# A change to a kernel

A Trainium2 kernel in Tile. Each change is traced through the code before it is run; then its result is given, and at the end why.

## The inputs

From the reference program:

~~~python
D_MODEL = 1024
BATCH = 1
SEQ = 1024
DEPTH = 1
EPS = 1e-6
POOL_WINDOWS = (2, 4, 8, 16)
N_POOL_GROUPS = len(POOL_WINDOWS)
POOL_WIDTH = D_MODEL // 2
POOL_GC = POOL_WIDTH // N_POOL_GROUPS
HEAD_DIM = 64
N_Q_HEADS = (D_MODEL // 2) // HEAD_DIM
N_KV_HEADS = 2
GROUP = N_Q_HEADS // N_KV_HEADS
ATTN_WIDTH = N_Q_HEADS * HEAD_DIM
KV_WIDTH = N_KV_HEADS * HEAD_DIM
WINDOW = 128
BLOCK = 128
NEG_INF = -1e30
ROPE_THETA = 500000.0
ROT_DIM = HEAD_DIM // 4
N_BRANCHES = 2
GATE_WIDTH = N_BRANCHES * D_MODEL
IN_SPLITS = (POOL_WIDTH, POOL_WIDTH + ATTN_WIDTH, POOL_WIDTH + ATTN_WIDTH + KV_WIDTH,
             POOL_WIDTH + ATTN_WIDTH + 2 * KV_WIDTH)
IN_WIDTH = POOL_WIDTH + ATTN_WIDTH + 2 * KV_WIDTH + GATE_WIDTH
D_FF = 4 * D_MODEL
kernel_name = "hybrid_pool_swa_sink_gated_block"
_drawn_inputs = setup_inputs
def setup_inputs(seed: int = 0) -> dict:
    key = jax.random.key(seed)
    ks = jax.random.split(key, 16)
    nrm = jax.random.normal
    f32 = jnp.float32
    def gain(k):
        return 1.0 + 0.1 * nrm(k, (DEPTH, D_MODEL), f32)
    return {
        "x": nrm(ks[0], (BATCH, SEQ, D_MODEL), f32),
        "g_mix_pre": gain(ks[1]),
        "w_in": nrm(ks[2], (DEPTH, D_MODEL, IN_WIDTH), f32) * D_MODEL ** -0.5,
        "b_in": 0.02 * nrm(ks[3], (DEPTH, IN_WIDTH), f32),
        "w_pool": nrm(ks[4], (DEPTH, N_POOL_GROUPS, POOL_GC, POOL_GC), f32) * POOL_GC ** -0.5,
        "pool_scale": 1.0 + 0.1 * nrm(ks[5], (DEPTH, POOL_WIDTH), f32),
        "attn_sinks": 0.5 * nrm(ks[6], (DEPTH, N_Q_HEADS), f32),
        "w_branch_pool": nrm(ks[7], (DEPTH, POOL_WIDTH, D_MODEL), f32) * POOL_WIDTH ** -0.5,
        "w_branch_attn": nrm(ks[8], (DEPTH, ATTN_WIDTH, D_MODEL), f32) * ATTN_WIDTH ** -0.5,
        "w_out": nrm(ks[9], (DEPTH, D_MODEL, D_MODEL), f32) * D_MODEL ** -0.5,
        "g_mix_post": gain(ks[10]),
        "g_mlp_pre": gain(ks[11]),
        "w_up": nrm(ks[12], (DEPTH, D_MODEL, D_FF), f32) * D_MODEL ** -0.5,
        "w_down": nrm(ks[13], (DEPTH, D_FF, D_MODEL), f32) * D_FF ** -0.5,
        "g_mlp_post": gain(ks[14]),
    }
def setup_inputs(seed=0):
    import zlib
    import numpy as np
    out = dict(_drawn_inputs(seed))
    spreads = {}
    factors = {'b_in': 3.3, 'attn_sinks': 8.0}
    for name, (base, spread) in spreads.items():
        noise = np.random.default_rng([zlib.crc32(name.encode()), seed]).standard_normal(out[name].shape)
        drawn = base * np.exp(spread * noise) if base else spread * noise
        out[name] = __import__('jax').numpy.asarray(drawn.astype(out[name].dtype))
    for name, factor in factors.items():
        out[name] = (out[name] * factor).astype(out[name].dtype)
    return out
~~~

## The kernel

This version passes the check below. Parts that the changes do not touch are left out, as marked.

~~~python
import numpy as np
from contextlib import ExitStack
import concourse.bass as bass
import concourse.tile as tile
from concourse import mybir
from concourse._compat import with_exitstack
F32 = mybir.dt.float32
F32R = mybir.dt.float32r
AF = mybir.ActivationFunctionType
ALU = mybir.AluOpType
AX = mybir.AxisListType
P = 128
S = 1024
D = 1024
NT = S // P
NK = D // P
EPS = 1e-6
NEG = -1e30
WINDOWS = (2, 4, 8, 16)
NH = 8
HD = 64
ROT = 16
THETA = 500000.0
F = 4096
NF = F // P
HEAD_ORDER = (0, 4, 1, 5, 2, 6, 3, 7)
PASSES = ((0, 0), (0, 1), (1, 0))
C_ID = 0
C_MASK = C_ID + P
C_COS = C_MASK + 2 * P
C_SIN = C_COS + NT * 8
C_CNT = C_SIN + NT * 8
C_N = C_CNT + 16
V_G = 0
V_BU = V_G + 8
V_BG = V_BU + 4
V_PS = V_BG + 16
V_ONE = V_PS + 4
V_N = V_ONE + 1
@with_exitstack
def block_kernel(ctx: ExitStack, tc, xt, x, consts, vecs, sinks, b_qkv, g_post, g_mlp, g_mlp_post,
# ... lines 42 to 44 left out
    cp = ctx.enter_context(tc.tile_pool(name="cp", bufs=1))
    bcp = ctx.enter_context(tc.tile_pool(name="bcp", bufs=2))
    st = ctx.enter_context(tc.tile_pool(name="st", bufs=3))
    wp = ctx.enter_context(tc.tile_pool(name="wp", bufs=6))
    sp = ctx.enter_context(tc.tile_pool(name="sp", bufs=3))
    psa_pool = tc.tile_pool(name="psa", bufs=1, space=bass.MemoryType.PSUM)
# ... lines 51 to 53 left out
    def nm(s):
        cnt[0] += 1
        return f"{s}_{cnt[0]}"
    def stage(shape):
        return st.tile([P] + shape, F32, tag="st", name=nm("st"))
    def wslot(shape):
        return wp.tile([P] + shape, F32R, tag="wh", name=nm("wh"))
    yp_pool = tc.tile_pool(name="yy", bufs=4, side="right")
    yy = yp_pool.__enter__()
    ga_ = ctx.enter_context(tc.tile_pool(name="ga", bufs=6))
    ap_pool = tc.tile_pool(name="ap", bufs=1)
    ap_ = ap_pool.__enter__()
    def at(tag, bufs, shape, dt=F32):
        return ap_.tile([P] + shape, dt, tag=tag, name=nm(tag), bufs=bufs)
    def bank(tag, shape=None):
        return psum["pool"].tile([P] + (shape or [512]), F32, tag=tag, name=nm(tag), bufs=psum["bufs"][tag])
    def small(n=8, tag="sm"):
        return sp.tile([P, n], F32, tag=tag, name=nm(tag))
    def flat(t):
        return t.rearrange("p a b -> p (a b)")
    def f32(ap):
        return ap.bitcast(F32)
    def split(hi, lo, src, eng=dve, first=None):
        if first is None:
            act.copy(hi, src)
        else:
            first.tensor_copy(hi, src)
        eng.tensor_tensor(lo, src, f32(hi), ALU.subtract)
# ... lines 82 to 84 left out
        ms = small()
# ... lines 86 to 96 left out
    ROOT_D = D ** -0.5
    def rsqrt_sum(out_r, a, b, n=1):
        s = small()
        ms = small()
        if n == 1:
            act.activation(s[:, :1], a, AF.Sqrt, bias=b)
            dve.tensor_tensor(ms[:, :1], a, b, ALU.add)
        else:
            dve.tensor_tensor(ms[:, :n], a, b, ALU.add)
            act.activation(s[:, :n], ms[:, :n], AF.Sqrt)
        r = small()
        dve.reciprocal(r[:, :n], s[:, :n])
        t = small()
        if n == 1:
            dve.scalar_tensor_tensor(t[:, :1], r[:, :1], r[:, :1], ms[:, :1], ALU.mult, ALU.mult)
        else:
            dve.tensor_tensor(t[:, :n], r[:, :n], r[:, :n], ALU.mult)
            dve.tensor_tensor(t[:, :n], t[:, :n], ms[:, :n], ALU.mult)
        dve.tensor_scalar(t[:, :n], t[:, :n], -0.5, 1.5, ALU.mult, ALU.add)
        dve.tensor_tensor(out_r, r[:, :n], t[:, :n], ALU.mult)
    cst = cp.tile([P, C_N], F32, name="cst")
    vec = cp.tile([P, V_N], F32, name="vec")
    snk = cp.tile([P, NH], F32, name="snk")
    nsnk = cp.tile([P, NH], F32, name="nsnk")
    r1 = cp.tile([P, NT], F32, name="r1")
    eps = cp.tile([P, 1], F32, name="eps")
    zeros = cp.tile([P, P], F32R, name="zeros")
# ... lines 124 to 127 left out
    pad = sp.tile([P, 32], F32, name="pad", bufs=1)
# ... lines 129 to 135 left out
    def bcast(src, n):
        t = bcp.tile([P, 1024], F32, tag="bc", name=nm("bc"))
        nc.sync.dma_start(t[:, :n], src.unsqueeze(0).broadcast_to([P, n]))
        return t
    xpool = tc.tile_pool(name="xp", bufs=16, side="right", reuse_waits="tile")
# ... lines 141 to 143 left out
    def mm_q(n, k, bq):
        for j, (xh, h) in enumerate(PASSES):
            pe.matmul(bq, xs_[k][n // 4][:, xh, n % 4 * P:(n % 4 + 1) * P], wq[k][:, h, :],
                      start=k == 0 and j == 0, stop=k == NK - 1 and j == 2)
    def bkv_of(n):
        return bkv[n // 2 * 2][:, n % 2, :] if n < 4 else bkv[n][:, 0, :]
    def mm_kv(n, k, joint=False):
        for j, (xh, h) in enumerate(PASSES):
            pe.matmul(bkv_of(n), xs_[k][n // 4][:, xh, n % 4 * P:(n % 4 + 1) * P],
                      wkv[k // 2][:, h, k % 2, :], start=k == 0 and j == 0 and not (joint and n % 2),
                      stop=k == NK - 1 and j == 2 and not (joint and n % 2 == 0))
# ... lines 155 to 158 left out
    for j in range(8):
        pe.matmul(bz, zeros, zeros.unsqueeze(1).broadcast_to([P, 4, P]), start=j == 0, stop=j == 7)
    def scaled(t, xs, gk, th, a, b):
        src = xs[:, th * 512 + a:th * 512 + b]
        act.activation(t[:, 0, a:b], src, AF.Identity, scale=gk)
        dve.scalar_tensor_tensor(t[:, 1, a:b], src, gk, f32(t[:, 0, a:b]), ALU.mult, ALU.subtract)
    later = []
    ssq = small()
    def square_row(n):
        t = at(*(("qkv", 3) if n % 2 == 0 else ("s4", 4)), [S])
        nc.sync.dma_start(t, x[n])
        act.activation(t, t, AF.Square, accum_out=ssq[:, n:n + 1])
    for k in range(NK):
        xs = at("s4", 4, [S])
# ... lines 173 to 189 left out
        halves_ = [xp.tile([P, 2, 512], F32R, tag="x", name=nm("x")) for _ in range(2)]
        gk = vec[:, V_G + k:V_G + k + 1]
        q = wslot([2, 512]) if k < 6 else ga_.tile([P, 2, 512], F32R, tag="ga", name=nm("wq"))
        if k % 2 == 0:
            wkv.append(ga_.tile([P, 2, 2, 256], F32R, tag="ga", name=nm("wkv")))
# ... lines 195 to 227 left out
    def tf_of(n):
        if n not in tfs:
            tfs[n] = flat(yy.tile([P, 2, 512], F32, tag="y", name=nm("tf"))) if n in (2, 3, 7) else at("qkv", 3, [1024])
        return tfs[n]
    def pre_q(n):
        dve.scalar_tensor_tensor(tf_of(n)[:, :512], bq[n], r1[:, n:n + 1], bq_b[:, :512], ALU.mult, ALU.add)
    def pre_kv(n):
        dve.scalar_tensor_tensor(tf_of(n)[:, 512:768], bkv_of(n), r1[:, n:n + 1], bq_b[:, 512:768], ALU.mult, ALU.add)
    def rotate(n):
# ... lines 237 to 242 left out
        b = sp.tile([P, 10, 2, 8], F32, tag="rb", name=nm("rb"), bufs=1)
# ... lines 244 to 249 left out
    def split_v(src, tag, bufs):
        t = at(tag, bufs, [6, HD], F32R)
        pool.memset(f32(t[:, ::5, :]), 0.0)
        split(t[:, 1::3, :], t[:, 2:4, :], src, pool, pool)
        return flat(t)
# ... lines 255 to 275 left out
    SCALE = HD ** -0.5
    def wide(ap):
        return ap.unsqueeze(1).unsqueeze(1).broadcast_to([P, 2, 2, P])
    def score_all(n):
        for g in range(2):
            score(n, g)
# ... lines 282 to 299 left out
    def score_prev(n, g):
        s4, other = prev.pop((n, g))
        dve.copy_predicated(s4, wide(from_prev), other)
    def softmax_max(n):
        s8 = scores[n].rearrange("p a b k -> p (a b) k")
        nmx, es, den = (sp.tile([P, NH], F32, tag=t, name=nm(t)) for t in ("nmx", "es", "den"))
        dve.tensor_reduce(nmx, s8, AX.X, ALU.max)
        dve.scalar_tensor_tensor(nmx, nmx, -SCALE, nsnk, ALU.mult, ALU.min)
        dve.tensor_tensor(es, snk, nmx, ALU.add)
        soft[n] = s8, nmx, es, den
    def softmax_exp(n, heads):
        s8, nmx, es, den = soft[n]
        if heads[0] == 0:
            act.activation(es, es, AF.Exp)
        for h in heads:
            act.activation(s8[:, h], s8[:, h], AF.Exp, scale=SCALE, bias=nmx[:, h:h + 1], accum_out=den[:, h:h + 1])
    def softmax_scale(n):
        s8, nmx, es, den = soft.pop(n)
        dve.tensor_tensor(den, den, es, ALU.add)
        dve.reciprocal(den, den)
        dve.tensor_tensor(s8, s8, den.unsqueeze(2).broadcast_to([P, NH, P]), ALU.mult)
    probs = {}
    def attend_t(n):
        s8 = scores.pop(n)
        pt = [at("s4", 4, [NH, P], F32R) for _ in range(2)]
        bs = bank("sc", [2, 4, P])
        for kv in range(2):
            for m in range(4):
                pe.transpose(bs[:, kv, m], s8[:, kv, m], ident)
        for kv in range(2):
            split(*(t[:, 4 * kv:4 * kv + 4] for t in pt), bs[:, kv])
        probs[n] = pt, None
    def attend_own(n):
        if n:
            pt = probs[n][0]
            pc = [at("s4", 4, [NH, P], F32R) for _ in range(2)]
            for t, s in zip(pc, pt):
                dve.tensor_tensor(t, f32(s), own_t.unsqueeze(1).broadcast_to([P, NH, P]), ALU.mult)
            probs[n] = pt, pc
    WINDOW = ((HD, 0), (3 * HD, 4 * HD))
    def attend_v(n):
        pt, pc = probs.pop(n)
        yt = yy.tile([P, 2, 512], F32, tag="y", name=nm("yt"))
# ... lines 343 to 352 left out
    rb = bcp.tile([P, 1024], F32, tag="bc", name="rb_all")
    def make_rb():
        row = z_dram[0][0]
        nc.sync.dma_start(row.rearrange("(n p) -> p n", p=P), r1)
        nc.sync.dma_start(rb, row.unsqueeze(0).broadcast_to([P, S]))
    def load_w(src, shape):
        ws = stage(shape)
        nc.sync.dma_start(ws, src)
        hi, lo = wslot(shape), wslot(shape)
        split(hi, lo, ws)
        return hi, lo
    def mm_fm(bs, whi, wlo, rhs, nk):
        for k in range(nk):
            for th in range(2):
                for hl in range(2):
                    pe.matmul(bs[th], whi[:, k, :], rhs(k, hl, th), start=k == 0 and hl == 0, stop=False)
            for th in range(2):
                pe.matmul(bs[th], wlo[:, k, :], rhs(k, 0, th), start=False, stop=k == nk - 1)
    def xr(k, hl, th):
        return xs_[k][th][:, hl, :]
    OPERAND = {1: "B11", 2: "B21", 3: "B22", 4: "T4", 5: "T1", 6: "T2", 7: "T3"}
    class Pairs:
        def __init__(self, src, big, result, close_first, close0, close1):
            self.src, self.big, self.result = src, big, result
            self.close_first, self.close0, self.close1 = close_first, close0, close1
            self.X = {n: [None] * 4 for n in OPERAND.values()}
            self.raw, self.w, self.sums, self.f0, self.b1 = {}, {}, {}, {}, {}
        def load(self, f, t=None):
            t = stage([NK, P]) if t is None else t
            nc.sync.dma_start(t, self.src[f])
            self.raw[f] = t
        def operand(self, p, i):
            r0, r1_ = self.raw[2 * p], self.raw.get(2 * p + 1)
            if i in (5, 6, 3):
                if p not in self.sums:
                    self.sums[p] = ga_.tile([P, 2, 4, P], F32, tag="ga", name=nm("ws"))
                    dve.tensor_tensor(self.sums[p][:, 0], r1_[:, :4], r1_[:, 4:], ALU.add)
                src, s2 = self.sums[p][:, 0], self.sums[p][:, 1]
                if i == 6:
                    dve.tensor_tensor(s2, src, r0[:, :4], ALU.subtract)
                    src = s2
                elif i == 3:
                    src = r0[:, 4:]
                    dve.tensor_tensor(src, src, s2, ALU.subtract)
            elif i == 7:
                src = r0[:, :4]
                dve.tensor_tensor(src, r0[:, :4], r1_[:, :4], ALU.subtract)
            else:
                src = r0[:, :4] if i == 1 else r0[:, 4:] if i == 2 else r1_[:, 4:]
            t = self.big([2, 4, P]) if i in (5, 6, 7) and p else wslot([2, 4, P])
            split(t[:, 0], t[:, 1], src)
            self.w[p, i] = t
        def prepare(self, p):
            self.load(2 * p)
            self.operand(p, 1)
            self.operand(p, 2)
        def mm(self, b, p, i, kts=range(4), after=False):
            w, xo = self.w[p, i], self.X[OPERAND[i]]
            for kt in kts:
                for j, (wh, xh) in enumerate(PASSES):
                    pe.matmul(b, w[:, wh, kt, :], xo[kt][:, xh, :], start=not after and kt == 0 and j == 0,
                              stop=kt == 3 and j == 2, skip_group_check=after)
        def m1(self, p, b, f=None):
            self.b1[p] = b
            self.mm(b, p, 1)
            self.f0[p] = self.result() if f is None else f
            act.copy(self.f0[p][:, 512:], b)
        def m2(self, p):
            b = self.b1.pop(p)
            self.mm(b, p, 2, after=True)
            self.close_first(self.f0[p][:, :512], b)
# ... lines 424 to 452 left out
    def flush(todo):
        while todo:
            todo.pop(0)()
    def ar(shape):
        return ga_.tile([P] + shape, F32R, tag="ga", name=nm("ar"))
    def load_u(gi):
        ws = stage([NK, P])
        nc.sync.dma_start(ws, w_u[gi])
        def parts():
            wu[gi] = wslot([NK, P]), wslot([NK, P])
            split(*wu[gi], ws)
        between[1].append(parts)
    def load_wb(gi):
        ws = stage([D])
        nc.sync.dma_start(ws, w_bp[gi])
        def parts():
            hi, lo = wb[gi] = wslot([D]), wslot([D])
            sc = vec[:, V_PS + gi:V_PS + gi + 1]
            act.activation(hi, ws, AF.Identity, scale=sc)
            dve.scalar_tensor_tensor(lo, ws, sc, f32(hi), ALU.mult, ALU.subtract)
        between[0].append(parts)
    def u_half(gi, th):
        if th == 0:
            ut[gi] = ga_.tile([P, S], F32, tag="ga", name=nm("u"))
# ... lines 477 to 491 left out
    def wb_mm(gi):
        whi, wlo = wb[gi]
        t = ga_.tile([P, D], F32, tag="ga", name=nm("wt"))
# ... lines 495 to 533 left out
    def fill(t):
        owed[0] += t
        while owed[0] > 0:
            c = next(stream, None)
            if c is None:
                owed[0] = 0.0
                return
            owed[0] -= c
    def pool_in(gi, u, place):
        w = WINDOWS[gi]
        act.activation(u, u, AF.Identity, bias=vec[:, V_BU + gi:V_BU + gi + 1])
        src, step = u, 1
        while step < w:
            t = place()
            dve.tensor_tensor(t[:, step:], src[:, step:], src[:, :S - step], ALU.add)
            dve.tensor_copy(t[:, :step], src[:, :step])
            src, step = t, 2 * step
        dve.scalar_tensor_tensor(u[:, w - 1:], src[:, w - 1:], 1.0 / w, u[:, w - 1:], ALU.mult, ALU.subtract)
        dve.tensor_tensor(src[:, :w - 1], src[:, :w - 1], cst[:, C_CNT:C_CNT + w - 1], ALU.mult)
        dve.tensor_tensor(u[:, :w - 1], src[:, :w - 1], u[:, :w - 1], ALU.subtract)
    def y_place():
        return flat(yy.tile([P, 2, 512], F32, tag="y", name=nm("t")))
    def gate_first(f, b):
        dve.tensor_tensor(f, b, rb[:, :512], ALU.mult)
    def gate_close(m, f):
        act.activation(f, f, AF.Sigmoid, bias=vec[:, V_BG + m:V_BG + m + 1])
        nc.scalar.dma_start(z_dram[m], f)
    def gate_close0(m, f):
        dve.tensor_tensor(f[:, 512:], f[:, 512:], rb[:, 512:], ALU.mult)
        gate_close(m, f)
    def gate_close1(m, f):
        dve.tensor_tensor(f, f, rb, ALU.mult)
        gate_close(m, f)
    def gate_result():
        return flat(yy.tile([P, 2, 512], F32, tag="y", name=nm("z")))
    gt = Pairs(w_g, ar, gate_result, gate_first, gate_close0, gate_close1)
    raw_x = {}
    def load_x(kt, place):
        for k in (kt, 4 + kt):
            t = place()
            nc.sync.dma_start(t, xt[k])
            raw_x.setdefault(kt, []).append(t)
# ... lines 576 to 590 left out
    for kt in range(4):
        for n, (k, th) in (("B11", (kt, 0)), ("B21", (4 + kt, 0)), ("B22", (4 + kt, 1))):
            gt.X[n][kt] = xs_[k][th]
    LOW, HIGH = range(4), range(4, 8)
    with tc.manual_schedule(engines={mybir.EngineType.PE, mybir.EngineType.DVE, mybir.EngineType.Activation}):
# ... lines 596 to 630 left out
        wpt = yy.tile([P, 2, 4, P], F32R, tag="y", name="wpt")
# ... lines 632 to 672 left out
        load_x(1, lambda: ga_.tile([P, S], F32, tag="ga", name=nm("xr")))
        for _ in build_gate(0, lambda: xp.tile([P, 2, 512], F32R, tag="x", name=nm("T"))):
# ... lines 675 to 677 left out
    psum["pool"] = ctx.enter_context(tc.tile_pool(name="ps", bufs=4, space=bass.MemoryType.PSUM,
                                                reuse_waits="tile"))
    psum["bufs"] = {"at": 4, "mm": 4}
    gp_pool = tc.tile_pool(name="gp", bufs=17, reuse_waits="tile")
    gp = gp_pool.__enter__()
    def g32(shape):
        return gp.tile([P] + shape, F32, tag="g", name=nm("g"))
    def gr(shape):
        return gp.tile([P] + shape, F32R, tag="g", name=nm("gr"))
    NG0, NHELD = 8, 6
    def first(p):
        gt.m1(p, bank("mm"), g32([S]) if 2 <= p < NHELD else None)
    def second(p):
        gt.m2(p)
        if p >= NHELD:
            nc.scalar.dma_start(z_dram[2 * p], gt.f0.pop(p))
    def later_builds():
        for kt in (1, 2, 3):
            yield from build_gate(kt, lambda: gr([2, 512]))
    with tc.manual_schedule(engines={mybir.EngineType.PE, mybir.EngineType.DVE, mybir.EngineType.Activation,
# ... lines 698 to 704 left out
        for p in range(NG0):
# ... lines 706 to 718 left out
            if p == 1:
                load_x(3, lambda: ga_.tile([P, S], F32, tag="ga", name=nm("xr")))
# ... lines 721 to 728 left out
    def load_attn():
        for kh in range(2):
            for th in range(2):
                ws, wl = stage([2, 512]), stage([2, 512])
                for kv in range(2):
                    src = y_dram[4 * kv + 2 * kh:4 * kv + 2 * kh + 2, :, th * 512:(th + 1) * 512]
# ... lines 735 to 738 left out
                hi = xp.tile([P, 2, 512], F32R, tag="x", name=nm("yahi"))
                lo = xp.tile([P, 2, 512], F32R, tag="x", name=nm("yalo"))
                split(hi, lo, ws)
                asp[th][kh] = (hi, lo)
    for p in range(8):
# ... lines 744 to 746 left out
        if p > 1:
            gt.load(2 * p)
            gt.load(2 * p + 1, g32([NK, P]) if p > 2 else None)
        for i in (6, 7, 5, 4, 3) if p else (5, 4, 3):
            gt.operand(p, i)
        tag = "at" if p % 2 == 0 else "mm"
        gt.rest(p, gate_result(), bank(tag), bank(tag), bank(tag), then=load_attn if p == 7 else None,
                b4=None if p else bank("mm"))
    def gate_load(m):
        t = g32([S])
        nc.sync.dma_start(t, z_dram[m])
        return t
    def branch(w, rhs, z):
        whi, wlo = load_w(w, [4, P])
        bs = [bank("mm"), bank("mm")]
        mm_fm(bs, whi, wlo, rhs, 4)
        for th in range(2):
            sl = slice(th * 512, (th + 1) * 512)
            dve.tensor_tensor(z[:, sl], z[:, sl], bs[th], ALU.mult)
        return z
    def pool_part(gi):
        u = yy.tile([P, S], F32, tag="y", name=nm("d"))
        nc.sync.dma_start(u, u_dram[gi])
        pool_in(gi, u, y_place)
        hi = xp.tile([P, S], F32R, tag="x", name=nm("yphi"))
        lo = xp.tile([P, S], F32R, tag="x", name=nm("yplo"))
        split(hi, lo, u)
        ysp[gi] = hi, lo
# ... lines 775 to 783 left out
    def parts(hi, lo):
        return hi, lo
    def flip(dst, src):
        act.activation(dst, src, AF.Identity, scale=-1.0)
    def split_half(tile_, src):
        t = tile_([2, 512])
        split(t[:, 0, :], t[:, 1, :], src)
        return t[:, 0, :], t[:, 1, :]
    def merged(m):
        zp = zm[m]
        first, second = zp[:, :512], zp[:, 512:]
        if m < 4:
            if m % 2 == 0:
                s3raw.append(ga_.tile([P, 2, 512], F32, tag="ga", name=nm("s3")))
# ... lines 798 to 806 left out
    def dma_sums(m):
        if 0 <= m - 6 < 4:
            nc.gpsimd.dma_start(zm[m - 2][:, :512], zm[m - 6][:, :512], accum_op=ALU.add)
        if 0 <= m - 5 < 4:
            nc.gpsimd.dma_start(zm[m - 5][:, :512], zm[m - 5][:, 512:], accum_op=ALU.add)
        if 0 <= m - 4 < 4:
            nc.gpsimd.dma_start(zm[m - 4][:, 512:], zm[m][:, 512:], accum_op=ALU.add)
    def wo_rows(c, h, j):
        return w_o[4 * h + 2 * c:4 * h + 2 * c + 2].rearrange("k p n -> p k n")[:, :, 512 * j:512 * j + 512]
    def wo_split(name, c, src, tile_):
        hi, lo = tile_(name + "h"), tile_(name + "l")
        split(hi, lo, flat(src))
        Wm.setdefault(name, [None] * 4)
        for i in range(2):
            Wm[name][2 * c + i] = hi[:, i * 512:(i + 1) * 512], lo[:, i * 512:(i + 1) * 512]
    def wo_raw(name, c, tile_):
        h, j = {"B11": (0, 0), "B12": (0, 1), "B21": (1, 0), "B22": (1, 1)}[name]
        t = tile_([2, 512])
        nc.sync.dma_start(t, wo_rows(c, h, j))
        return t
    def wo_add(t, name, c):
        h, j = {"B11": (0, 0), "B12": (0, 1), "B21": (1, 0), "B22": (1, 1)}[name]
        nc.gpsimd.dma_start(t, wo_rows(c, h, j), accum_op=ALU.add)
    def wo_early(name):
        return yy.tile([P, D], F32R, tag="y", name=nm(name))
    def wraw(shape):
        return wp.tile([P] + shape, F32, tag="wh", name=nm("qr"))
    nc.sync.dma_start(gm, g_mlp.rearrange("(k p) -> p k", p=P))
    gate_of, wraw_of, w_of, bs_of = {}, {}, {}, {}
    def bp_load(m):
        wraw_of[m] = stage([4, P])
        nc.sync.dma_start(wraw_of[m], wbp_dram[m])
    def bp_split(m):
        w_of[m] = wslot([4, P]), wslot([4, P])
        split(*w_of[m], wraw_of.pop(m))
    def bp_mul(m):
        zp = gate_of.pop(m)
        for th in range(2):
            sl = slice(th * 512, (th + 1) * 512)
            dve.tensor_tensor(zp[:, sl], zp[:, sl], bs_of[m][th], ALU.mult)
        dve.tensor_tensor(zp, zp, za[m], ALU.add)
        zm.append(zp)
    b11 = {}
    MANUAL = {mybir.EngineType.PE, mybir.EngineType.DVE, mybir.EngineType.Activation,
              mybir.EngineType.Pool}
    with tc.manual_schedule(engines=MANUAL):
        q1 = [wo_raw("B11", c, wraw) for c in range(2)]
        for c in range(2):
            wo_add(q1[c], "B12", c)
        bp_load(0)
        gate_of[0] = gate_load(0)
        bp_split(0)
        bp_load(1)
        for m in range(8):
# ... lines 861 to 873 left out
            if m in (4, 5):
                b11[m - 4] = wo_raw("B11", m - 4, stage)
            if m in (5, 6):
                wo_split("B11", m - 5, b11[m - 5], wo_early)
    xpool.__exit__(None, None, None)
    xqpool = tc.tile_pool(name="xq", bufs=4, side="right", reuse_waits="tile")
    xq = xqpool.__enter__()
    opool = tc.tile_pool(name="wo", bufs=12, side="right", reuse_waits="tile")
    wo = opool.__enter__()
    def wo_tile(name):
        return wo.tile([P, D], F32R, tag="wo", name=nm(name))
    gpost_b = bcast(g_post, D)
    junk_b = bcp.tile([P, D], F32, tag="bc", name="junk_b")
    b21 = [wo_raw("B21", c, stage) for c in range(2)]
    def mean_sq(src_halves, junk_halves):
        a = small(2, "sq")
        for i in range(2):
            act.activation(junk_halves[i], src_halves[i], AF.Square, scale=ROOT_D, accum_out=a[:, i:i + 1])
        b = small()[:, :1]
        dve.tensor_scalar(b, a[:, 0:1], EPS, None, ALU.add)
        r = small(1, "rr")
        rsqrt_sum(r, a[:, 1:2], b)
        return r
    def halves(t):
        return t[:, :512], t[:, 512:]
    hs = [None] * NT
    ct, sq2 = [None] * NT, [None] * NT
    def wo_mm(bs, a, w, after=False):
        for t in range(4):
            for k in range(4):
                for j, (ah, wh) in enumerate(PASSES):
                    pe.matmul(bs[t], Am[a][k][ah][:, t * P:(t + 1) * P], Wm[w][k][wh],
                              start=not after and k == 0 and j == 0, stop=k == 3 and j == 2, skip_group_check=after)
            yield t
    def out_sq(n, h):
        if sq2[n] is None:
            sq2[n] = sp.tile([P, 2], F32, tag=f"sq2_{n}", name=nm("sq2"), bufs=1)
        act.activation(junk_b[:, :512], ct[n][:, h * 512:(h + 1) * 512], AF.Square, scale=ROOT_D,
                       accum_out=sq2[n][:, h:h + 1])
    def out_post(n):
        t = ct[n]
        last = 1 if n < 4 else 0
        if n >= 4:
            xs = stage([D])
            nc.sync.dma_start(xs, x[n])
        b = small()[:, :1]
        dve.tensor_scalar(b, sq2[n][:, 1 - last:2 - last], EPS, None, ALU.add)
        r = small(1, "rr")
        rsqrt_sum(r, sq2[n][:, last:last + 1], b)
        dve.scalar_tensor_tensor(t, t, r, gpost_b, ALU.mult, ALU.mult)
        if n < 4:
            nc.gpsimd.dma_start(t, x[n], accum_op=ALU.add)
        else:
            dve.tensor_tensor(t, t, xs, ALU.add)
        nc.sync.dma_start(x1_dram[n], t)
    def out_norm(n):
        t = ct[n]
        r = mean_sq(halves(t), halves(junk_b))
        act.activation(t, t, AF.Identity, scale=r)
        hs[n] = t
    raw = [None] * 4
    def tr_block(th, k):
        b = bank("at", [4, P])
        for i in range(4):
            pe.transpose(b[:, i, :], hs[4 * th + i][:, k * P:(k + 1) * P], ident)
        return flat(b)
    def build_first(kt, h):
        if h == 0:
            raw[kt] = g32([2, 512])
        b = tr_block(0, 4 * h + kt)
        t = gr([2, 512])
        g = gm[:, 4 * h + kt:4 * h + kt + 1]
        act.activation(t[:, 0, :], b, AF.Identity, scale=g)
        dve.scalar_tensor_tensor(t[:, 1, :], b, g, f32(t[:, 0, :]), ALU.mult, ALU.subtract)
        act.activation(raw[kt][:, h, :], b, AF.Identity, scale=g)
        X["B21" if h else "B11"][kt] = t
    def tr_second(kt):
        return tr_block(1, kt), tr_block(1, 4 + kt)
    def build_second(kt, b12, b22):
        tmp = ga_.tile([P, 2, 512], F32, tag="ga", name=nm("tt"))
        r11, r21 = raw[kt][:, 0, :], raw[kt][:, 1, :]
        t3, t2 = tmp[:, 0, :], tmp[:, 1, :]
        g1, g2 = gm[:, kt:kt + 1], gm[:, 4 + kt:5 + kt]
        act.activation(t3, b12, AF.Identity, scale=g1)
        dve.scalar_tensor_tensor(r11, b12, g1, r11, ALU.mult, ALU.subtract)
        dve.scalar_tensor_tensor(t2, b22, g2, r11, ALU.mult, ALU.subtract)
        dve.scalar_tensor_tensor(t3, b22, g2, t3, ALU.mult, ALU.subtract)
        dve.tensor_tensor(r21, r21, t2, ALU.subtract)
        for name, src in (("T2", t2), ("T1", r11), ("T3", t3), ("B22", b22), ("T4", r21)):
            if name == "B22":
                t = ar([2, 512])
            else:
                t = (yy.tile([P, 2, 512], F32R, tag="y", name=nm(name)) if kt == 0 else
                     fp.tile([P, 2, 512], F32R, tag="T", name=nm(name)))
            if name == "B22":
                act.activation(t[:, 0, :], src, AF.Identity, scale=g2)
                dve.scalar_tensor_tensor(t[:, 1, :], src, g2, f32(t[:, 0, :]), ALU.mult, ALU.subtract)
            else:
                split(t[:, 0, :], t[:, 1, :], src)
            X[name][kt] = t
    def up_close_first(f, b):
        act.activation(f, b, AF.Relu)
    f_odd = {}
    def up_close0(m, f):
        act.activation(f[:, 512:], f[:, 512:], AF.Relu)
        act.activation(f, f, AF.Square)
        def store():
            g = f_odd.pop(m + 1)
            t = g32([2, 512])
            s4 = (g32([S]) if m < 2 * NF0 else bcp.tile([P, S], F32, tag="bc", name=nm("s4")))[:, :512]
# ... lines 984 to 994 left out
    def flush():
        while stores:
            stores.pop()()
    def up_close1(m, f):
        act.activation(f, f, AF.Relu)
        act.activation(f, f, AF.Square)
        f_odd[m] = f
        nc.scalar.dma_start(f_dram[m // 2][:, 2:4, :], f.rearrange("p (a b) -> p a b", b=512))
    def up_big(shape):
        return xq.tile([P] + shape, F32R, tag="x1", name=nm("wx"))
    up = Pairs(w_up, up_big, lambda: g32([S]), up_close_first, up_close0, up_close1)
    X = up.X
    with tc.manual_schedule(engines=MANUAL):
# ... lines 1008 to 1014 left out
        for t in wo_mm(bm, "A11", "B11"):
            if t == 0:
                wo_split("B21", 0, b21[0], wo_tile)
            elif t == 1:
                dma_sums(8)
                wo_split("B21", 1, b21[1], wo_tile)
            ct[4 + t] = xq.tile([P, D], F32, tag="x1", name=nm("c2"))
            act.copy(ct[4 + t][:, :512], bm[t])
        flip(gpost_b[:, 512:], gpost_b[:, 512:])
        def s12(k):
            hi, lo = gr([D]), gr([D])
            split(hi, lo, zm[k])
            Am["S2"][k] = hi[:, :512], lo[:, :512]
            Am["S1"][k] = hi[:, 512:], lo[:, 512:]
        b22 = [wo_raw("B22", c, stage) for c in range(2)]
        s12(0)
        s12(1)
        up.load(0)
        for t in wo_mm(bm, "A12", "B21", True):
            ct[t] = yy.tile([P, D], F32, tag="y", name=nm("c1"))
            act.copy(ct[t][:, :512], bm[t])
            if t < 2:
                wo_split("Q1", t, q1[t], wo_tile)
                wo_add(q1[t], "B22", t)
            else:
                s12(t)
            if t == 0:
                dma_sums(9)
        for c in range(2):
            wo_split("B22", c, b22[c], wo_tile)
        ba = [bank("at") for _ in range(4)]
        for t in wo_mm(ba, "S1", "Q1"):
            act.copy(ct[4 + t][:, 512:], ba[t])
            Am["A22"][t] = split_half(ar, zm[4 + t][:, 512:])
            if t < 2:
                wo_split("Q2", t, q1[t], wo_tile)
                wo_add(q1[t], "B21", t)
            else:
                for k in (2 * t - 4, 2 * t - 3):
                    Am["S4"][k] = split_half(gr, zm[4 + k][:, :512])
        up.operand(0, 1)
        up.operand(0, 2)
        up.load(2)
        bm = [bank("mm") for _ in range(4)]
        for t in wo_mm(bm, "S2", "Q2"):
            u = ct[4 + t]
            dve.tensor_tensor(u[:, :512], u[:, :512], bm[t], ALU.subtract)
            nc.gpsimd.dma_start(u[:, 512:], u[:, :512], accum_op=ALU.add)
            out_sq(t, 0)
            Am["S3"][t] = split_half(gr, s3raw[t // 2][:, t % 2, :])
            if t > 1:
                wo_split("Q3", t - 2, q3[t - 2], wo_tile)
        for t in wo_mm(ba, "S4", "B22", True):
            dve.tensor_tensor(ct[t][:, 512:], ct[4 + t][:, :512], ba[t], ALU.add)
            out_sq(t, 1)
            if t:
                out_post(t - 1)
            if t > 1:
                wo_split("Q4", t - 2, q1[t - 2], wo_tile)
        out_post(3)
        up.operand(1, 1)
        up.operand(1, 2)
        up.load(4)
        bm = [bank("mm") for _ in range(4)]
        for t in wo_mm(bm, "S3", "Q3"):
            out_norm(t)
            u = ct[4 + t]
            dve.tensor_tensor(u[:, 512:], u[:, 512:], bm[t], ALU.add)
            out_sq(4 + t, 1)
        up.operand(2, 1)
        up.operand(2, 2)
        up.load(6)
        for t in wo_mm(bm, "A22", "Q4", True):
            u = ct[4 + t]
            dve.tensor_tensor(u[:, :512], u[:, :512], bm[t], ALU.add)
            out_sq(4 + t, 0)
            if t:
                out_post(3 + t)
            if t > 1:
                out_norm(2 + t)
            build_first(t, 0)
            build_first(t, 1)
    opool.__exit__(None, None, None)
    fpool = tc.tile_pool(name="fp", bufs=12, side="right", reuse_waits="tile")
    fp = fpool.__enter__()
    NP = NF // 2
    NF0 = 7
    A_OF = {1: 0, 7: 1, 2: 2, 4: 3, 5: 4, 6: 5, 3: 6}
    B_OF = {"B11": (0, 0), "B12": (0, 1), "B21": (1, 0), "B22": (1, 1)}
    NS = NF // 4
# ... lines 1105 to 1107 left out
    def f_block(c, s_):
        return f_rows[s_, c]
    def w_block(name, s_):
        h, dj = B_OF[name]
        return w_rows[s_, h][:, :, dj * 512:(dj + 1) * 512]
    def m1_late(p):
        up.m1(p, bank("mm"), bcp.tile([P, S], F32, tag="bc", name=nm("f0")) if p < 6 else None)
    def first_kt(kt):
        up.mm(b6, 0, 6, (kt,))
        up.mm(b7, 0, 7, (kt,))
    with tc.manual_schedule(engines={mybir.EngineType.PE, mybir.EngineType.DVE, mybir.EngineType.Activation}):
        out_post(NT - 1)
        out_norm(NT - 2)
        up.load(8)
        up.load(10)
        up.m1(0, bank("mm"))
        up.operand(3, 1)
        up.m1(1, bank("mm"))
        up.operand(3, 2)
        out_norm(NT - 1)
        up.m1(2, bank("mm"))
        up.operand(4, 1)
        up.m1(3, bank("mm"))
        up.operand(4, 2)
        up.load(0)
        up.load(1)
        up.load(12)
        tr = tr_second(0)
        build_second(0, *tr)
        up.m2(0)
        up.operand(5, 1)
        tr = tr_second(1)
        up.m2(1)
        up.operand(5, 2)
        build_second(1, *tr)
        m1_late(4)
        tr = tr_second(2)
        up.m2(2)
        up.operand(0, 6)
        up.operand(0, 7)
        m1_late(5)
        tr3 = tr_second(3)
        up.m2(3)
        up.operand(6, 1)
        up.operand(6, 2)
        build_second(2, *tr)
        up.m2(4)
# ... lines 1155 to 1160 left out
        for i in (5, 4, 3):
            up.operand(0, i)
        for kt in range(1, 4):
            first_kt(kt)
    def load_pair(p):
        up.load(2 * p)
        up.load(2 * p + 1, g32([NK, P]))
    load_pair(1)
    up.rest(0, ga_.tile([P, S], F32, tag="ga", name="f1_first"), b6, b7, bank("at"), done=(6, 7),
            b4=bank("mm"))
    for p in range(1, NP):
        first = p < NF0
        for i in (6, 7, 5, 4, 3) if first else (1, 6, 2, 7, 5, 4, 3):
            up.operand(p, i)
        tag = "at" if p % 2 == 0 else "mm"
        if p == NP - 1:
            for s_, (ft, wt) in ((0, (stage([2, 512]), stage([2, 512]))), (1, (stage([2, 512]), g32([2, 512]))),
                                 (2, (g32([2, 512]), g32([2, 512])))):
                nc.sync.dma_start(ft, f_block(A_OF[1], s_))
# ... lines 1180 to 1188 left out
        if not first:
            up.m1(p, bank(tag))
        up.rest(p, g32([S]), bank(tag), bank(tag), bank(tag))
        stores.pop(0)()
    flush()
    gfin_b = bcast(g_mlp_post, D)
# ... lines 1195 to 1198 left out
    rpool = tc.tile_pool(name="rp", bufs=24, side="right", reuse_waits="tile")
    rp = rpool.__enter__()
    dl = ctx.enter_context(tc.tile_pool(name="dl", bufs=16, reuse_waits="tile"))
    def acc4(name):
        return [dl.tile([P, 512], F32, tag="acc", name=nm(name), bufs=16) for _ in range(4)]
    def raw_tile():
        return dl.tile([P, 2, 512], F32, tag="raw", name=nm("raw"), bufs=4)
    sq = sp.tile([P, 2, NT], F32, tag="fsq", name="fsq", bufs=1)
    rr = sp.tile([P, NT], F32, tag="frr", name="frr", bufs=1)
    junk = dl.tile([P, 512], F32, tag="junk", name="junk", bufs=1)
    res, xf = {}, {}
    def resident(name, s_):
        t = rp.tile([P, 2, 512], F32, tag="w", name=nm(name))
        nc.sync.dma_start(t, w_block(name, s_))
        res[name, s_] = t
    def streamed(name, s_):
        t = raw_tile()
        nc.sync.dma_start(t, w_block(name, s_))
        return t
    def operands(i, s_):
# ... lines 1219 to 1246 left out
        if i == PRODUCTS[-1] and s_ >= NS - 2:
            fo, wo_ = ([rp.tile([P, 2, 512], F32R, tag="w", name=nm("hold")) for _ in range(2)] for _ in range(2))
# ... lines 1249 to 1253 left out
        opers[i, s_] = fo, wo_
    def down_mm(i, s_, bs, after, order, last=(NS - 1, 1)):
        for s2, k2, t in order:
            fo, wo_ = opers[i, s2]
            for j, (fh, wh) in enumerate(PASSES):
                pe.matmul(bs[t], fo[fh][:, k2, t * P:(t + 1) * P], wo_[wh][:, k2, :],
                          start=not after and s2 == 0 and k2 == 0 and j == 0,
                          stop=(s2, k2) == last[:2] and j == 2, skip_group_check=after)
    def fin_sq(n, dj, v):
        act.activation(junk, v, AF.Square, scale=ROOT_D, accum_out=sq[:, dj, n:n + 1])
    def fin_gain(dj, o, v):
        dve.tensor_tensor(o, v, gfin_b[:, dj * 512:(dj + 1) * 512], ALU.mult)
    def fin_half(n, dj, v):
        fin_sq(n, dj, v)
        fin_gain(dj, v, v)
    def load_x1(n):
        t = rp.tile([P, 2, 512], F32, tag="w", name=nm("xf"))
        nc.sync.dma_start(flat(t), x1_dram[n])
        xf[n] = t
    def add_eps(ns, dj):
        dve.tensor_scalar(sq[:, dj, ns], sq[:, dj, ns], EPS, None, ALU.add)
    def fin_out(n, hv):
        if n not in xf:
            t = stage([2, 512])
            nc.sync.dma_start(flat(t), x1_dram[n])
            xf[n] = t
        for dj in (1, 0):
            o = xf[n][:, dj, :]
            dve.scalar_tensor_tensor(o, hv[dj][n % 4], rr[:, n:n + 1], o, ALU.mult, ALU.add)
            (nc.scalar if dj and n == NT - 1 else nc.sync).dma_start(out[n][:, dj * 512:(dj + 1) * 512], o)
    def last_tile(i, n, b, order):
        t = n - 4
        sums = small(2, "sq")
        b2 = bank("mm", [256])
        for h, o in ((0, b[:, :256]), (1, b2)):
            c = slice(h * 256, (h + 1) * 256)
            for s2, k2, _ in order:
                fo, wo_ = opers[i, s2]
# ... lines 1292 to 1296 left out
            else:
                dve.tensor_tensor(u[t][:, c], u[t][:, c], b2, ALU.add)
            act.activation(junk[:, c], u[t][:, c], AF.Square, scale=ROOT_D, accum_out=sums[:, h:h + 1])
        e = small()[:, :1]
        dve.tensor_tensor(e, sq[:, 1, n:n + 1], sums[:, 0:1], ALU.add)
        s, ms, r, t2 = (small()[:, :1] for _ in range(4))
        act.activation(s, sums[:, 1:2], AF.Sqrt, bias=e)
        dve.scalar_tensor_tensor(c11[t], u[t], -0.5, gfin_b[:, :512], ALU.mult, ALU.mult)
        dve.tensor_tensor(ms, sums[:, 1:2], e, ALU.add)
        dve.reciprocal(r, s)
        dve.scalar_tensor_tensor(t2, r, r, ms, ALU.mult, ALU.mult)
        dve.scalar_tensor_tensor(t2, t2, 3.0, r, ALU.subtract, ALU.mult)
# ... lines 1309 to 1313 left out
    PRODUCTS = (1, 5, 2, 3, 6, 7, 4)
    LATE = 3
    LATE_ORDER = ([(5, 0), (5, 1), (6, 0), (7, 0)], [(6, 1), (7, 1)], [(5, 2), (6, 2), (7, 2)],
# ... lines 1317 to 1320 left out
    AHEAD = 2
# ... lines 1322 to 1392 left out
    def fm(w, nm_):
        kk = w.shape[0] // P
        return c(w.reshape(kk, P, nm_, P).transpose(2, 1, 0, 3))
# ... lines 1396 to 1432 left out
def kernel(**inputs):
# ... lines 1434 to 1437 left out
    for name, arr in _layout(inputs):
        arrays[f"in_{name}_dram"] = np.ascontiguousarray(arr)
        args.append(nc.dram_tensor(f"in_{name}_dram", arr.shape, F32, kind="ExternalInput").ap())
    x1 = nc.dram_tensor("x1_dram", (NT, P, D), F32, kind="Internal").ap()
    spill = nc.dram_tensor("spill_dram", (28, P, S), F32, kind="Internal").ap()
    wbp = nc.dram_tensor("wbp_dram", (8, P, 4, P), F32, kind="Internal").ap()
    fd = nc.dram_tensor("f_dram", (NF // 2, P, 7, 512), F32, kind="Internal").ap()
    out = nc.dram_tensor("out_0_dram", (NT, P, D), F32, kind="ExternalOutput").ap()
# ... lines 1446 to 1450 left out
~~~

## The check

Each version is built for the chip and then run in the instruction-level simulator with its race detector on. The run must end, and the outputs must be finite and agree with the reference within bounds. A version can fail by a data race, a semaphore race, a deadlock, NaN or inf, wrong values, a read of memory that it has not written, or a refusal by the build. The simulator fills memory that was never written with NaN and refuses most reads of bytes that still belong to an earlier tile. Tile gives a tile its slot at its first write; tiles of one tag take their slots in the order in which the code first writes them, while other ready work may be reordered; a deadlock over slots is found when the kernel is built.

## Change 1, to the kernel above

~~~diff
--- before.py
+++ after.py
@@ -905,32 +905,48 @@
                     pe.matmul(bs[t], Am[a][k][ah][:, t * P:(t + 1) * P], Wm[w][k][wh],
                               start=not after and k == 0 and j == 0, stop=k == 3 and j == 2, skip_group_check=after)
             yield t
+    osq = sp.tile([P, 2, NT], F32, tag="osq", name="osq", bufs=1)
+    nsq = sp.tile([P, NT], F32, tag="nsq", name="nsq", bufs=1)
+    orr = sp.tile([P, 2, NT], F32, tag="orr", name="orr", bufs=1)
+    ort = sp.tile([P, 3, NT], F32, tag="ort", name="ort", bufs=1)
     def out_sq(n, h):
-        if sq2[n] is None:
-            sq2[n] = sp.tile([P, 2], F32, tag=f"sq2_{n}", name=nm("sq2"), bufs=1)
         act.activation(junk_b[:, :512], ct[n][:, h * 512:(h + 1) * 512], AF.Square, scale=ROOT_D,
-                       accum_out=sq2[n][:, h:h + 1])
-    def out_post(n):
+                       accum_out=osq[:, h, n:n + 1])
+    def norm_sq(n):
+        act.activation(junk_b, ct[n], AF.Square, scale=ROOT_D, accum_out=nsq[:, n:n + 1])
+    rooted = {}
+    def root(which, ns):
+        s, ms = ort[:, 0, ns], ort[:, 1, ns]
+        if which == 0:
+            dve.scalar_tensor_tensor(ms, osq[:, 0, ns], EPS, osq[:, 1, ns], ALU.add, ALU.add)
+        else:
+            dve.tensor_scalar(ms, nsq[:, ns], EPS, None, ALU.add)
+        act.activation(s, ms, AF.Sqrt)
+        rooted[which, ns.start] = s, ms
+    def invert(which, ns):
+        s, ms = rooted.pop((which, ns.start))
+        n = ns.stop - ns.start
+        r, t = small()[:, :n], small()[:, :n]
+        dve.reciprocal(r, s)
+        dve.tensor_tensor(t, r, r, ALU.mult)
+        dve.tensor_tensor(t, t, ms, ALU.mult)
+        dve.tensor_scalar(t, t, -0.5, 1.5, ALU.mult, ALU.add)
+        dve.tensor_tensor(orr[:, which, ns], r, t, ALU.mult)
+    xres = {}
+    def out_scale(n):
         t = ct[n]
-        last = 1 if n < 4 else 0
-        if n >= 4:
-            xs = stage([D])
-            nc.sync.dma_start(xs, x[n])
-        b = small()[:, :1]
-        dve.tensor_scalar(b, sq2[n][:, 1 - last:2 - last], EPS, None, ALU.add)
-        r = small(1, "rr")
-        rsqrt_sum(r, sq2[n][:, last:last + 1], b)
-        dve.scalar_tensor_tensor(t, t, r, gpost_b, ALU.mult, ALU.mult)
+        dve.scalar_tensor_tensor(t, t, orr[:, 0, n:n + 1], gpost_b, ALU.mult, ALU.mult)
         if n < 4:
             nc.gpsimd.dma_start(t, x[n], accum_op=ALU.add)
         else:
-            dve.tensor_tensor(t, t, xs, ALU.add)
+            dve.tensor_tensor(t, t, xres.pop(n), ALU.add)
         nc.sync.dma_start(x1_dram[n], t)
-    def out_norm(n):
-        t = ct[n]
-        r = mean_sq(halves(t), halves(junk_b))
-        act.activation(t, t, AF.Identity, scale=r)
-        hs[n] = t
+    def norm_scale(n):
+        act.activation(ct[n], ct[n], AF.Identity, scale=orr[:, 1, n:n + 1])
+        hs[n] = ct[n]
+    def load_res(n):
+        xres[n] = stage([D])
+        nc.sync.dma_start(xres[n], x[n])
     raw = [None] * 4
     def tr_block(th, k):
         b = bank("at", [4, P])
@@ -944,8 +960,8 @@
         t = gr([2, 512])
         g = gm[:, 4 * h + kt:4 * h + kt + 1]
         act.activation(t[:, 0, :], b, AF.Identity, scale=g)
+        act.activation(raw[kt][:, h, :], b, AF.Identity, scale=g)
         dve.scalar_tensor_tensor(t[:, 1, :], b, g, f32(t[:, 0, :]), ALU.mult, ALU.subtract)
-        act.activation(raw[kt][:, h, :], b, AF.Identity, scale=g)
         X["B21" if h else "B11"][kt] = t
     def tr_second(kt):
         return tr_block(1, kt), tr_block(1, 4 + kt)
@@ -1064,36 +1080,65 @@
             Am["S3"][t] = split_half(gr, s3raw[t // 2][:, t % 2, :])
             if t > 1:
                 wo_split("Q3", t - 2, q3[t - 2], wo_tile)
+        p01, p23, p45 = slice(0, 2), slice(2, 4), slice(4, 6)
         for t in wo_mm(ba, "S4", "B22", True):
             dve.tensor_tensor(ct[t][:, 512:], ct[4 + t][:, :512], ba[t], ALU.add)
             out_sq(t, 1)
-            if t:
-                out_post(t - 1)
-            if t > 1:
-                wo_split("Q4", t - 2, q1[t - 2], wo_tile)
-        out_post(3)
-        up.operand(1, 1)
-        up.operand(1, 2)
-        up.load(4)
+            if t < 2:
+                wo_split("Q4", t, q1[t], wo_tile)
+            if t == 2:
+                root(0, p01)
+            if t == 3:
+                invert(0, p01)
+                out_scale(0)
+                out_scale(1)
         bm = [bank("mm") for _ in range(4)]
         for t in wo_mm(bm, "S3", "Q3"):
-            out_norm(t)
+            if t == 0:
+                root(0, p23)
+            if t == 1:
+                invert(0, p23)
+                out_scale(2)
+                out_scale(3)
+                up.operand(1, 1)
+                up.operand(1, 2)
+            if t == 2:
+                norm_sq(0)
+                norm_sq(1)
+                root(1, p01)
+            if t == 3:
+                invert(1, p01)
+                norm_scale(0)
+                norm_scale(1)
             u = ct[4 + t]
             dve.tensor_tensor(u[:, 512:], u[:, 512:], bm[t], ALU.add)
             out_sq(4 + t, 1)
-        up.operand(2, 1)
-        up.operand(2, 2)
-        up.load(6)
+        load_res(4)
+        load_res(5)
         for t in wo_mm(bm, "A22", "Q4", True):
+            if t == 0:
+                norm_sq(2)
+                norm_sq(3)
+                root(1, p23)
+            if t == 1:
+                invert(1, p23)
+                norm_scale(2)
+                norm_scale(3)
+            if t == 2:
+                root(0, p45)
+                for kt in range(2):
+                    build_first(kt, 0)
+                invert(0, p45)
             u = ct[4 + t]
             dve.tensor_tensor(u[:, :512], u[:, :512], bm[t], ALU.add)
             out_sq(4 + t, 0)
-            if t:
-                out_post(3 + t)
-            if t > 1:
-                out_norm(2 + t)
-            build_first(t, 0)
-            build_first(t, 1)
+            if t == 2:
+                out_scale(4)
+                load_res(6)
+                out_scale(5)
+                load_res(7)
+        for kt in range(2, 4):
+            build_first(kt, 0)
     opool.__exit__(None, None, None)
     fpool = tc.tile_pool(name="fp", bufs=12, side="right", reuse_waits="tile")
     fp = fpool.__enter__()
@@ -1116,16 +1161,36 @@
         up.mm(b6, 0, 6, (kt,))
         up.mm(b7, 0, 7, (kt,))
     with tc.manual_schedule(engines={mybir.EngineType.PE, mybir.EngineType.DVE, mybir.EngineType.Activation}):
-        out_post(NT - 1)
-        out_norm(NT - 2)
+        p67 = slice(6, 8)
+        root(0, p67)
+        norm_sq(4)
+        norm_sq(5)
+        root(1, p45)
+        up.m1(0, bank("mm"))
+        invert(0, p67)
+        out_scale(6)
+        out_scale(7)
+        for kt in range(4):
+            build_first(kt, 1)
+        invert(1, p45)
+        norm_scale(4)
+        norm_scale(5)
+        up.m1(1, bank("mm"))
+        norm_sq(6)
+        norm_sq(7)
+        root(1, p67)
+        up.load(4)
+        up.operand(2, 1)
+        up.operand(2, 2)
+        up.load(6)
+        up.operand(3, 1)
+        invert(1, p67)
+        norm_scale(6)
+        norm_scale(7)
+        up.m1(2, bank("mm"))
+        up.operand(3, 2)
         up.load(8)
         up.load(10)
-        up.m1(0, bank("mm"))
-        up.operand(3, 1)
-        up.m1(1, bank("mm"))
-        up.operand(3, 2)
-        out_norm(NT - 1)
-        up.m1(2, bank("mm"))
         up.operand(4, 1)
         up.m1(3, bank("mm"))
         up.operand(4, 2)
~~~

### Trace

1. Diff by hunk.
 - Hunk 1: `out_sq` writes column n of `osq` instead of a per-n `sq2` tile. `out_post`/`out_norm` become `norm_sq`, `root`, `invert`, `out_scale`, `norm_scale`, `load_res`, over `osq`, `nsq`, `orr`, `ort` (tag bufs=1 in `sp`).
 - Hunk 2: `build_first` moves the `raw` activation ahead of the DVE subtract, both reading bank b (tag "at").
 - Hunk 3: Q4 splits move to t=0,1 of the S4 loop; roots are paired; `operand(1,*)` moves into S3; `load(4)`, `load(6)` and `operand(2,*)` leave; `load_res(4..7)` enter (tag "st", 3 slots); only h=0 builds remain.
 - Hunk 4: the next section takes roots 6,7, the h=1 builds, `norm_scale(4..7)`, loads 4 and 6, and `operand(2,*)`.

2. Space in `sp`. Added: 64 + 32 + 64 + 96 = 256 bytes per partition. Removed: eight 8-byte `sq2_n` tiles and the three-slot tag "rr", used only by the uncalled `mean_sq`. `small(2, "sq")` survives in `last_tile`. Growth is negligible.

3. Are statistics read before they are written? First trip: `root(0, p01)` at S4 t=2 reads `osq[:, 0, 0:2]`, written by `out_sq(0,0)`, `out_sq(1,0)` in the S2 loop, and `osq[:, 1, 0:2]`, written at S4 t=0,1. `root(0, p23)` at S3 t=0 follows `out_sq(3, 1)`. Middle: `root(0, p45)` at A22 t=2 reads half 1 from S3 t=0,1 and half 0 from A22 t=0,1. Last: `root(0, p67)` follows A22 t=3's `out_sq(7, 0)`. For `nsq`, each `norm_sq` pair stands directly before its `root(1, ...)`. Every column is written first.

4. `ort` is indexed by n and not by `which`, so can one root clobber another? `root(0,p01)`/`invert(0,p01)` close at S4 t=3; `root(1,p01)` starts at S3 t=2. p23: inverted at S3 t=1, rooted again at A22 t=0. p45: inverted at A22 t=2, rooted again in the next section. p67: `invert(0, p67)` precedes `root(1, p67)`. No overlap. `rooted` keys (which, start) are pushed and popped once each.

5. Arithmetic. `scalar_tensor_tensor(ms, osq0, EPS, osq1, ALU.add, ALU.add)` gives the sum of the two scaled half sums plus EPS. `norm_sq` with `scale=ROOT_D` over all 1024 columns gives the mean square. `invert` forms r·(1.5 − 0.5·r²·ms), the same Newton step as `rsqrt_sum`. `orr[:, which, n:n+1]` is a [P,1] fp32 scalar, legal as the DVE pointer scalar and as the activation scale. All operands are SBUF from partition 0, so the Vector hang over differing quadrants in the Trainium skill's VectorE page does not apply.

6. Order around `ct[n]`. For n<4: DVE scale, gpsimd accumulate, sync store to `x1_dram`, `norm_sq`, then the in-place `norm_scale`. These are accesses to one tile in program order, so the store's read is tracked before `norm_scale` overwrites. For n=4..7, `xres.pop(n)` needs `load_res(n)`: 4 and 5 are loaded after S3, 6 and 7 inside A22 t=2, popped in the next section. Names and order match. `out_scale(6)` follows the last addition to `ct[6]`.

7. Stage slots, three of them. Writes in order: b22_0 (A), b22_1 (B), load0 (C), load2 (A), res4 (B, free after the B22 splits), res5 (C, free after `operand(0,2)`), res6 (A, free after `operand(1,2)` at S3 t=1), res7 (B, free after `out_scale(4)`), load4 (C, after `out_scale(5)`), load6 (A, after `out_scale(6)`), load8 (B, after `out_scale(7)`), load10 (C, after `operand(2,2)`), then load(0) into A after `operand(3,2)`. Does any release come behind an instruction needing that load? `out_scale(6)` and `out_scale(7)` stand before `operand(2,1)`, the first reader of load4; `operand(3,2)` precedes load(0)'s readers. No cycle.

8. Tag "wo", 12 slots, with Q4 written earlier. B21, Q1, B22 fill 12; Q2 takes B21's four, Q3 takes Q1's. At S4 t=0, must Q4 wait for B22, still being read by t=1..3? Q2's four are free once S2·Q2 ends on PE, ahead of S4. Live then: Q3, B22, Q4 = 12. Even if it had to wait for B22, PE's remaining S4 matmuls need only existing S4, B22 and `ba`, so they would proceed. Q4's source `q1[t]` had its "B21" add issued in the S1 loop.

9. Tag "wh", 6 slots: q1 twice, then operands (0,1), (0,2), (1,1), (1,2). q1's slots are released by Q4 splits before `operand(1,1)`. `operand(2,*)` follows `m1(0)` and `m1(1)`. `operand(3,1)` can have a slot freed by those; `operand(3,2)` stands after `m1(2)`, `operand(4,2)` after `m1(3)`. Whether `q3` also uses this tag lies in left-out lines, but its reads end in S2, before any of the moved operands.

10. Tag "g", 17 slots. h=0 builds take 8 (raw plus split), `m1(0)` 9, h=1 builds 13, `m1(1..3)` 16. The earlier order reached the same 16. `raw` is still obtained at h=0 and first written there. S-operands are released by products ahead of these on PE.

11. Builds against products. `build_first(0,0)` at A22 t=2 transposes `hs[0..3]`; `norm_scale(2)`, `norm_scale(3)` were issued at t=1. Its "at" banks were emptied by the S4 additions. `m1` reads only "B11", complete for kt=0..3 at the end of the first section; "B21" is first read by `m2(0)`, after the four h=1 builds. `build_second` needs `raw[kt][:, 1, :]`, written there too. Could hunk 2 put ScalarE and VectorE on one bank together? The subtract also reads `t[:, 0, :]`, and Tile serialises different engines' accesses to a bank; the moved activation is simply a further predecessor in program order.

12. Manual queues. PE's transposes wait on `norm_scale(3)`, which waits on DVE `invert(1,p23)`, which waits on the Act root at t=0, all earlier in every queue. In the next section Act `norm_sq(4)` waits on DVE `out_scale(4)`, earlier; DVE's `root(1,p45)` waits on that `norm_sq`; `m1(0)`'s copy waits on PE, whose inputs are from the previous section. `hs[4..7]` are set before `tr_second(0)`. Acyclic.

13. Tag "bc" has two slots, `gpost_b` and `junk_b`. `m1_late(4)` and `m1_late(5)` reuse them; last uses are `out_scale(7)` and `norm_sq(7)`, both earlier. The yy tiles `ct[0..3]` are held until the h=1 builds, which precede `build_second(0)`'s tiles.

14. Weighing: the riskiest new access is the stage chain of residuals ahead of load4; `out_scale(6)` and `out_scale(7)` standing before `up.load(4)` and `up.operand(2, 1)` close it. No fault is found; the forecast is a pass, with left-out lines as the remaining risk.

Verdict before the run: it passes the check (chance of passing: 86 in 100).

### Result

The version passed the check.

## Why change 1 passed

A near version deadlocked:

~~~text
DeadlockException: Deadlock detected!
Tile st_753_4645 (needed by I-4646, InstDMACopy from kernel.py::382) is waiting for a slot of tag 'st' of pool 'st' (bufs=3); all of that tag's slots are held by st_720_4485, st_721_4490, st_750_4637.
Tile sm_730_4539 (needed by I-4542, InstActivation from kernel.py::924) is waiting for a slot of tag 'sm' of pool 'sp' (bufs=3); all of that tag's slots are held by sm_728_4533, sm_729_4534, sm_731_4540.
If the tiles on a line above must be live at the same time, raise bufs= for their tag or give some of them another tag.
  line 1511, in kernel: with tile.TileContext(nc) as tc:
~~~

From that version to this one:

~~~diff
--- before.py
+++ after.py
@@ -907,19 +907,19 @@
             yield t
     osq = sp.tile([P, 2, NT], F32, tag="osq", name="osq", bufs=1)
-    nsq = sp.tile([P, 2, NT], F32, tag="nsq", name="nsq", bufs=1)
-    orr = sp.tile([P, 4, NT], F32, tag="orr", name="orr", bufs=1)
+    nsq = sp.tile([P, NT], F32, tag="nsq", name="nsq", bufs=1)
+    orr = sp.tile([P, 2, NT], F32, tag="orr", name="orr", bufs=1)
+    ort = sp.tile([P, 3, NT], F32, tag="ort", name="ort", bufs=1)
     def out_sq(n, h):
         act.activation(junk_b[:, :512], ct[n][:, h * 512:(h + 1) * 512], AF.Square, scale=ROOT_D,
                        accum_out=osq[:, h, n:n + 1])
     def norm_sq(n):
-        act.activation(junk_b, ct[n], AF.Square, scale=ROOT_D, accum_out=nsq[:, 0, n:n + 1])
+        act.activation(junk_b, ct[n], AF.Square, scale=ROOT_D, accum_out=nsq[:, n:n + 1])
     rooted = {}
     def root(which, ns):
-        n = ns.stop - ns.start
-        s, ms = small()[:, :n], small()[:, :n]
+        s, ms = ort[:, 0, ns], ort[:, 1, ns]
         if which == 0:
             dve.scalar_tensor_tensor(ms, osq[:, 0, ns], EPS, osq[:, 1, ns], ALU.add, ALU.add)
         else:
-            dve.tensor_scalar(ms, nsq[:, 0, ns], EPS, None, ALU.add)
+            dve.tensor_scalar(ms, nsq[:, ns], EPS, None, ALU.add)
         act.activation(s, ms, AF.Sqrt)
         rooted[which, ns.start] = s, ms
~~~

The place most likely to break was the tag "sm" of `sp`, with three slots. The next section opens two roots before the first is closed: `root(0, p67)`, two `norm_sq`, `root(1, p45)`, and only then `invert(0, p67)`.

In the near version `s, ms = small()[:, :n], small()[:, :n]` gave each root two "sm" tiles held until its `invert`, four live in three slots. The message fits: sm_728 and sm_729 would be the first pair, sm_731 the second `ms` (written first, by VectorE), and sm_730 the `s` that the `act.activation(s, ms, AF.Sqrt)` I-4542 needs. Only `invert(0, p67)` frees the first pair, and its own `r` and `t` need "sm" slots too.

The "st" line looks like a consequence: st_720 and st_721 are likely the residuals 6 and 7, freed by `out_scale(6)` and `out_scale(7)` behind that `invert`; st_750 and st_753 are likely `up.load(4)` and `up.load(6)`. Counting the printed name calls on from st_720 gives the other numbers.

The passing version writes `s, ms = ort[:, 0, ns], ort[:, 1, ns]`. A root then takes no "sm" slot, `invert` takes two, and the open roots use columns 6–7 and 4–5. The deciding rule, slots held until the last access, comes from the message and the code.

On a chip. No chip run of this version is shown, and a pass in the simulator leaves that open.

The trace in hindsight. The forecast was right. Step 4 came nearest: it showed that `ort` columns do not clash while two roots are open, which makes the replacement sound. But no step counted the tag "sm", where the near version locked up; in the passing version `r` and `t` of one `invert` fill two of its three slots. Step 7's stage order (residuals 6 and 7, then load4, then load6) agrees with the four "st" names in the message, and the pass settles its doubt about a cycle. Step 9 rested partly on left-out lines for `q3`.

To carry over. When a computation is cut into an open and a close half so that several can be open at once, count the tiles each open half holds, plus those the close half takes, against the tag's slots, at the point in the schedule where most are open.
